# A change to a kernel

A Trainium2 kernel in raw Bass. Each change is traced through the code before it is run; then its result is given, and at the end why.

## The inputs

From the reference program:

~~~python
D_MODEL = 1024
BATCH = 1
SEQ = 1024
DEPTH = 2
GRID_W = 64
CTX_LEN = 256
Q_BLOCK = 128
ROPE_BASE = 10000.0
RMS_EPS = 1e-6
LN_EPS = 1e-5
MLA_HEADS = 8
MLA_Q_LORA = 384
MLA_KV_LORA = 256
MLA_NOPE = 64
MLA_ROPE = 32
MLA_V = 64
MLA_QK = MLA_NOPE + MLA_ROPE
MLA_SCALE = MLA_QK ** -0.5
HEAD_DIM = 64
GQA_HEADS = 8
GQA_KV_HEADS = 2
GQA_GROUP = GQA_HEADS // GQA_KV_HEADS
GQA_SCALE = HEAD_DIM ** -0.5
MIX_WIDTH = MLA_HEADS * MLA_V + GQA_HEADS * HEAD_DIM
IN_SPLITS = (MLA_Q_LORA,
             MLA_Q_LORA + MLA_KV_LORA,
             MLA_Q_LORA + MLA_KV_LORA + MLA_ROPE,
             MLA_Q_LORA + MLA_KV_LORA + MLA_ROPE + GQA_HEADS * HEAD_DIM,
             MLA_Q_LORA + MLA_KV_LORA + MLA_ROPE + (GQA_HEADS + GQA_KV_HEADS) * HEAD_DIM)
IN_COLS = MLA_Q_LORA + MLA_KV_LORA + MLA_ROPE + (GQA_HEADS + 2 * GQA_KV_HEADS) * HEAD_DIM
N_GROUPS = 4
EXPERTS_PER_GROUP = 8
N_EXPERTS = N_GROUPS * EXPERTS_PER_GROUP
TOP_K = 2
D_FF_EXPERT = 512
MOE_BLOCK = 128
def setup_inputs(seed: int = 0) -> dict:
    key = jax.random.key(seed)
    ks = jax.random.split(key, 26)
    f32 = jnp.float32
    L, D = DEPTH, D_MODEL
    def nrm(k, shape, scale):
        return jax.random.normal(k, shape, f32) * scale
    return {
        "x": nrm(ks[0], (BATCH, SEQ, D), 1.0),
        "c": nrm(ks[1], (BATCH, D), 1.0),
        "ctx": nrm(ks[2], (BATCH, CTX_LEN, D), 1.0),
        "c_ctx": nrm(ks[3], (D,), 1.0),
        "w_ada": nrm(ks[4], (L, D, 6 * D), D ** -0.5),
        "b_ada": nrm(ks[5], (L, 6 * D), 0.02),
        "w_in": nrm(ks[6], (L, D, IN_COLS), D ** -0.5),
        "g_q_a": 1.0 + nrm(ks[7], (L, MLA_Q_LORA), 0.02),
        "w_q_b": nrm(ks[8], (L, MLA_Q_LORA, MLA_HEADS * MLA_QK), MLA_Q_LORA ** -0.5),
        "g_kv_a": 1.0 + nrm(ks[9], (L, MLA_KV_LORA), 0.02),
        "w_kv_b": nrm(ks[10], (L, MLA_KV_LORA, MLA_HEADS * (MLA_NOPE + MLA_V)), MLA_KV_LORA ** -0.5),
        "g_gqa_q": 1.0 + nrm(ks[11], (L, HEAD_DIM), 0.02),
        "g_gqa_k": 1.0 + nrm(ks[12], (L, HEAD_DIM), 0.02),
        "w_o": nrm(ks[13], (L, MIX_WIDTH, D), MIX_WIDTH ** -0.5 * BETA),
        "ln1_g": 1.0 + nrm(ks[14], (L, D), 0.02),
        "ln1_b": nrm(ks[15], (L, D), 0.02),
        "w_router_grp": nrm(ks[16], (L, D, N_GROUPS), D ** -0.5),
        "b_router_grp": nrm(ks[17], (L, N_GROUPS), 0.01),
        "w_router_exp": nrm(ks[18], (L, D, N_EXPERTS), D ** -0.5),
        "b_router_exp": nrm(ks[19], (L, N_EXPERTS), 0.01),
        "w_gate": nrm(ks[20], (L, N_EXPERTS, D, D_FF_EXPERT), D ** -0.5),
        "w_up": nrm(ks[21], (L, N_EXPERTS, D, D_FF_EXPERT), D ** -0.5),
        "w_down": nrm(ks[22], (L, N_EXPERTS, D_FF_EXPERT, D), D_FF_EXPERT ** -0.5 * BETA),
        "ln2_g": 1.0 + nrm(ks[23], (L, D), 0.02),
        "ln2_b": nrm(ks[24], (L, D), 0.02),
    }
def setup_inputs(seed=0):
    import zlib
    import numpy as np
    out = dict(_drawn_inputs(seed))
    spreads = {}
    factors = {'ctx': 4.284,
     'g_q_a': 8.0,
     'g_kv_a': 8.0,
     'g_gqa_q': 8.0,
     'g_gqa_k': 8.0,
     'b_router_grp': 8.0,
     'b_router_exp': 6.266}
    for name, (base, spread) in spreads.items():
        noise = np.random.default_rng([zlib.crc32(name.encode()), seed]).standard_normal(out[name].shape)
        drawn = base * np.exp(spread * noise) if base else spread * noise
        out[name] = __import__('jax').numpy.asarray(drawn.astype(out[name].dtype))
    for name, factor in factors.items():
        out[name] = (out[name] * factor).astype(out[name].dtype)
    return out
~~~

## The kernel

This version passes the check below. Parts that the changes do not touch are left out, as marked.

~~~python
import numpy as np
import concourse.bass as bass
from concourse import mybir
from contextlib import ExitStack, contextmanager
F32 = mybir.dt.float32
I32 = mybir.dt.int32
F32R = mybir.dt.float32r
ALU = mybir.AluOpType
ACT = mybir.ActivationFunctionType
AX = mybir.AxisListType
P = 128
D = 1024
SEQ = 1024
CTX = 256
DEPTH = 2
KC = D // P
CT = CTX // P
LT = SEQ // P
NT = CT + LT
# ... lines 20 to 23 left out
H_MLA, QLORA, KVLORA, NOPE, ROPE, VD = 8, 384, 256, 64, 32, 64
# ... lines 25 to 34 left out
NGRP, PER, NE, TOPK, FF = 4, 8, 32, 2, 512
ALPHA = (2.0 * DEPTH) ** 0.25
# ... lines 37 to 42 stand in the diff
    def __init__(self, eng, sem):
        self.eng, self.sem, self.base, self.n = eng, sem, 0, 0
    def start(self, base):
        self.base, self.n = base, 0
    def step(self, ins):
# ... lines 48 to 50 left out
    def link(self, ins):
        self.eng.wait_ge(self.sem, self.step(ins) + 1)
@contextmanager
def semaphores(nc):
    got = []
    def new(name, start=1):
        got.append(nc.alloc_semaphore(name))
        if start:
            nc.sync.sem_inc(got[-1], start)
        return got[-1]
# ... lines 61 to 136 stand in the diff
        def sb(name, shape, dt=F32):
            return cx.enter_context(nc.sbuf_tensor(f"{name}{layer}", shape, dt))
        def sem(name, start=1):
            return new_semaphore(f"{name}{layer}", start)
        w_in = sb("w_in", [P, KC, Z_ALL])
        w_q = sb("w_q", [P, QLORA // P, H_MLA * QK])
        w_kv = sb("w_kv", [P, KVLORA // P, H_MLA * (NOPE + VD)])
        g_col = sb("g_col", [P, 5])
        g_row = sb("g_row", [P, G_ALL, HD])
        mod = sb("mod", [P, 2, 2, KC])
        modt = sb("modt", [P, NT, 2, KC])
        xt = sb("xt", [P, D])
# ... lines 149 to 155 left out
        qaT = sb("qaT", [P, 5, P])
# ... lines 157 to 169 left out
        v = sb("v", [P, (H_MLA + H_KV) * VD])
        rope_mla = sb("rope_mla", [P, NT, 2, ROPE])
# ... lines 172 to 178 stand in the diff
        z_full, z_out = sem("z_full"), sem("z_out")
        z_act, norm_in, norm_out, qa_ready = sem("z_act"), sem("norm_in"), sem("norm_out"), sem("qa_ready")
        up_full, up_act, up_dve = sem("up_full"), sem("up_act"), sem("up_dve")
        modt_ready, q_stored, eps_added = sem("modt_ready"), sem("q_stored"), sem("eps_added")
        g_hi, t_loaded = sem("g_hi"), sem("t_loaded")
        dve_step, act_step, pool_step = sem("dve_step"), sem("act_step"), sem("pool_step")
        block = cx.enter_context(nc.Block())
# ... lines 186 to 196 stand in the diff
                for n in range(2):
                    sp.dma_start(S["q_mla"][bass.ds(t, 1), n].rearrange("a p h n -> p (a h) n"),
                                 qT[n][:, :, :].bitcast(F32)).then_inc(q_stored, 16)
                    sp.dma_start(S["k_mla"][n, :, :, bass.ds(t * P, P)], kT[n][:, :, :].bitcast(F32)).then_inc(q_stored, 16)
                sp.dma_start(S["q_gqa"][bass.ds(t, 1)].rearrange("a p h n -> p (a h) n"), gqT[:, :, :].bitcast(F32)).then_inc(q_stored, 16)
                sp.dma_start(S["k_gqa"][:, :, bass.ds(t * P, P)], gkT[:, :, :].bitcast(F32)).then_inc(q_stored, 16)
# ... lines 203 to 247 stand in the diff
                act.wait_ge(t_full, g + 2)
                act.wait_ge(z_full, 3 * t + 1)
                for k in range(4):
                    ins = nc.scalar.activation(hT[:, k, :], tp[0][:, k, :], ACT.Identity,
# ... lines 252 to 257 stand in the diff
                act.wait_ge(z_act, t + 2)
                act.wait_ge(z_out, 2 * t + 2)
# ... lines 260 to 269 left out
            def part_b1(t, g):
                act.wait_ge(t_full, g + 4)
                act.wait_ge(up_full, 4 * t + 1)
                nc.scalar.activation(qaT[:, 0:3, :], tp[0][:, 0:3, :], ACT.Copy).then_inc(freed[0], 1)
                for n in range(2):
                    act.wait_ge(up_full, 4 * t + n + 2)
# ... lines 276 to 282 stand in the diff
                                     kv[:, :, NOPE:NOPE + VD], ACT.Copy).then_inc(up_act, 1)
                act.wait_ge(dve_step, PRE + A2 + 6 + t * (A2 + B1) + 1)
                nc.scalar.activation(gq2[:, :, 0, :], g_tok[:, 0:H_GQA, :], ACT.Copy)
                nc.scalar.activation(gk2[:, 0, :, :, :], g_tok[:, H_GQA:G_ALL, :].unsqueeze(2).to_broadcast([P, H_KV, 2, HD]),
                                     ACT.Copy).then_inc(g_hi, 1)
            def part_b2(t, g):
                act.wait_ge(q_stored, 16 * NST * t + 1)
                for n, dst in enumerate((kT, kT, qT, qT)):
                    act.wait_ge(t_full, g + 5 + n + 1)
                    h0 = 4 * (n % 2)
                    nc.scalar.activation(dst[0][:, h0:h0 + 4, :], tp[n % 2][0:QK, :, :], ACT.Copy).then_inc(hi_done, 1)
                act.wait_ge(t_full, g + 10)
# ... lines 295 to 311 stand in the diff
        @block.vector
        def _(dve):
            ch = Chain(dve, dve_step)
            def turn(dst, src, heads, half, table, tile):
                w = 4 * half
                cos = table[:, bass.ds(tile, 1), 0, :].to_broadcast([P, heads, w])
                sin = table[:, bass.ds(tile, 1), 1, :].to_broadcast([P, heads, w])
                a, b = r_a[:, 0:heads, 0:w], r_b[:, 0:heads, 0:w]
                ch.step(nc.vector.tensor_tensor(a, src, cos, ALU.mult))
                for part in range(2):
                    for h in range(2):
                        o, i = part * 2 * half + h * half, part * 2 * half + (1 - h) * half
                        last = ch.step(nc.vector.tensor_tensor(b[:, :, o:o + half], src[:, :, i:i + half],
                                                               sin[:, :, o:o + half], ALU.mult))
                dve.wait_ge(dve_step, last + 1)
                ch.link(nc.vector.tensor_tensor(dst, a, b, ALU.add))
            def part_a1(t, g):
                dve.wait_ge(t_full, g + 3)
                dve.wait_ge(z_full, 3 * t + 1)
                for k in range(4, KC):
                    ins = nc.vector.tensor_scalar(hT[:, k, :], tp[1][:, k - 4, :],
                                                  modt[:, bass.ds(t, 1), 1, k:k + 1].rearrange("p a b -> p (a b)"),
                                                  modt[:, bass.ds(t, 1), 0, k:k + 1].rearrange("p a b -> p (a b)"),
                                                  ALU.mult, ALU.add)
                ins.then_inc(freed[1], 1)
            def part_b1(t, g):
                dve.wait_ge(t_full, g + 5)
                dve.wait_ge(up_full, 4 * t + 1)
                nc.vector.tensor_copy(qaT[:, 3:5, :], tp[1][:, 0:2, :]).then_inc(freed[1], 1)
                turn(g_tok[:, :, :], gn[:, :, :], G_ALL, HD // 4, rope_gqa, t)
                dve.wait_ge(up_act, 3 * t + 3)
# ... lines 343 to 349 stand in the diff
                                      kv[:, :, NOPE:NOPE + VD]).then_inc(up_dve, 1)
                ch.step(nc.vector.tensor_copy(v[:, 8 * VD:10 * VD], vg[:, :]))
                dve.wait_ge(g_hi, t + 2)
                ch.step(nc.vector.tensor_tensor(gq2[:, :, 1, :], g_tok[:, 0:H_GQA, :], gq2[:, :, 0, :].bitcast(F32), ALU.subtract))
                ch.step(nc.vector.tensor_tensor(gk2[:, 1, :, :, :], g_tok[:, H_GQA:G_ALL, :].unsqueeze(2).to_broadcast([P, H_KV, 2, HD]),
                                                gk2[:, 0, :, :, :].bitcast(F32), ALU.subtract))
                ch.link(nc.vector.tensor_copy(k_tok[:, :, NOPE:QK],
                                              q_tok[:, H_MLA:H_MLA + 1, NOPE:QK].to_broadcast([P, H_MLA, ROPE])))
            def part_a2(t):
# ... lines 359 to 364 left out
                nc.vector.tensor_reduce(ms[:, 2:2 + G_ALL], sq[:, :, :], AX.X, ALU.add).then_inc(norm_in, 1)
# ... lines 366 to 371 left out
            def part_b2(t, g):
                dve.wait_ge(q_stored, 16 * NST * t + 1)
                for n, dst in enumerate((kT, kT, qT, qT)):
                    h0 = 4 * (n % 2)
                    dve.wait_ge(hi_done, 4 * t + n + 2)
                    nc.vector.tensor_tensor(dst[1][:, h0:h0 + 4, :], tp[n % 2][0:QK, :, :],
                                            dst[0][:, h0:h0 + 4, :].bitcast(F32), ALU.subtract).then_inc(freed[n % 2], 1)
                dve.wait_ge(t_full, g + 11)
# ... lines 380 to 386 stand in the diff
                                            GQA_SCALE, None, ALU.mult))
            ch.step(nc.vector.tensor_copy(g_row[:, H_GQA:G_ALL, :], r_a[:, 1:2, :].to_broadcast([P, H_KV, HD])))
            dve.wait_ge(w_loaded, 49)
            dve.wait_ge(t_loaded, 33)
            for k in range(3):
                ch.step(nc.vector.tensor_scalar(w_q[:, k, :], w_q[:, k, :], g_col[:, k:k + 1], None, ALU.mult))
            for k in range(2):
# ... lines 394 to 405 stand in the diff
            ch.start(PRE + (NT - 1) * (A2 + B1))
            part_a2(NT - 1)
            part_b1(NT - 1, 2 + TG * (NT - 1) - 2)
            part_b2(NT - 1, 2 + TG * (NT - 1) - 2)
        @block.tensor
        def _(pe):
            ident = C["ident"]
            def bank_free(b, n):
                pe.wait_ge(freed[b], n + 1)
            def part_x(t, taken):
                pe.wait_ge(x_loaded, 16 * (t + 1) + 1)
# ... lines 417 to 447 left out
            def part_up(t, taken):
                bank_free(0, taken + 1)
                HW = 4 * QK
                for n in range(2):
                    if n == 0:
                        pe.wait_ge(up_act, 3 * t + 1)
                        pe.wait_ge(up_dve, t + 1)
                    for k in range(3):
                        ins = nc.tensor.matmul(up[:, n, 0:HW], qaT[:, k, :], w_q[:, k, n * HW:(n + 1) * HW],
# ... lines 457 to 467 stand in the diff
                pe.wait_ge(dve_step, PRE + A2 + B1 + t * (A2 + B1) + 1)
                pe.wait_ge(up_act, 3 * t + 4)
                pe.wait_ge(up_dve, t + 2)
                gg = gq2[:, :, :, :].bitcast(F32).rearrange("p h a d -> p (h a d)")
                kk = gk2[:, :, :, :, :].bitcast(F32).rearrange("p a h b d -> p (a h b d)")
                groups([[(k_tok[:, h, :], QK) for h in range(4)], [(k_tok[:, h, :], QK) for h in range(4, 8)],
# ... lines 474 to 487 stand in the diff
                part_z(t, 1)
# ... lines 489 to 501 left out
def attention(nc, S, C, KV, layer, tiles, kb, name):
# ... lines 503 to 510 left out
    with ExitStack() as cx:
        new_semaphore = cx.enter_context(semaphores(nc))
        def sb(n, shape, dt=F32):
            return cx.enter_context(nc.sbuf_tensor(f"{n}_{name}{layer}", shape, dt))
        def sem(n, start=1):
            return new_semaphore(f"{n}_{name}{layer}", start)
# ... lines 517 to 526 left out
        tp = cx.enter_context(nc.psum_tensor(f"tp_{name}{layer}", [P, 4, P], F32))
# ... lines 528 to 530 left out
        t_full, t_dve, t_act = sem("t_full"), sem("t_dve"), sem("t_act")
# ... lines 532 to 534 left out
        block = cx.enter_context(nc.Block())
# ... lines 536 to 596 left out
                    ins = nc.tensor.transpose(tp[:, k - lo, :], pr[:, n % 2, k * P:(k + 1) * P], C["ident"][:, :])
# ... lines 598 to 687 left out
                    ins = nc.vector.tensor_scalar(diag[:, i, :], C["ident"][:, :], rinv[:, i:i + 1], None, ALU.mult)
# ... lines 689 to 711 left out
        def _(pool):
            with pool.Fori(0, turns) as t:
                for unit in range(UNITS):
                    pool.wait_ge(o_out, UNITS * t + unit + 2)
                    for a in range(2):
                        pool.dma_start(S["o_s"][bass.ds(2 * t + (first + a), 1), :, unit, :].rearrange("a p n -> p (a n)"),
                                       ot[:, a, :]).then_inc(o_stored, 16)
                    pool.wait_ge(o_stored, 32 * (UNITS * t + unit + 1))
                    pool.sem_inc(o_left, 1)
# ... lines 721 to 734 left out
def mix_and_route(nc, A, S, C, LG, layer, stream):
# ... lines 736 to 739 left out
    with ExitStack() as cx:
        new_semaphore = cx.enter_context(semaphores(nc))
        def sb(n, shape):
            return cx.enter_context(nc.sbuf_tensor(f"mr_{n}_{name}", shape, F32))
        def sem(n, start=1):
            return new_semaphore(f"mr_{n}_{name}", start)
# ... lines 746 to 750 left out
        xt = sb("xt", [P, D])
# ... lines 752 to 761 left out
        tp = [cx.enter_context(nc.psum_tensor(f"mr_tp{b}_{name}", [P, 4, P], F32)) for b in range(2)]
        mp = cx.enter_context(nc.psum_tensor(f"mr_mp_{name}", [P, D], F32))
        rp = cx.enter_context(nc.psum_tensor(f"mr_rp_{name}", [P, 512], F32))
        w_loaded, v_loaded, o_loaded, x_loaded = sem("w_loaded"), sem("v_loaded", 0), sem("o_loaded"), sem("x_loaded")
        t_full, t_act, t_dve = sem("t_full"), sem("t_act"), sem("t_dve")
# ... lines 767 to 770 left out
        block = cx.enter_context(nc.Block())
        STEPS = 9
        def row(ap, t):
            return ap.rearrange("(t p) n -> t p n", p=P)[bass.ds(t + first, 1)].rearrange("a p n -> p (a n)")
        @block.sync
        def _(sp):
            def load(t):
                sp.dma_start(ot[:, :, :], S["o_s"][bass.ds(t + first, 1)].rearrange("a p c n -> p (a c) n")).then_inc(o_loaded, 16)
            load(0)
            sp.dma_start(w_o[:, :, :], A["w_o"][layer].rearrange("(a p) n -> p a n", p=P)).then_inc(w_loaded, 16)
            with sp.Fori(1, n_tiles) as t:
                sp.wait_ge(o_taken, t + 1)
                load(t)
        @block.gpsimd
        def _(pool):
            for n, part in enumerate((2, 3, 4)):
                c0 = layer * 6 * D + part * D
                pool.dma_start(bc[:, n, :], S["ada"][stream, c0:c0 + D].partition_broadcast(P)).then_inc(v_loaded, 16)
            pool.dma_start(bc[:, 3, :], A["ln1_g"][layer].partition_broadcast(P)).then_inc(v_loaded, 16)
            pool.dma_start(bc[:, 4, :], A["ln1_b"][layer].partition_broadcast(P)).then_inc(v_loaded, 16)
            pool.dma_start(w_r[:, :, 0:NGRP], A["w_router_grp"][layer].rearrange("(a p) n -> p a n", p=P)).then_inc(v_loaded, 16)
            pool.dma_start(w_r[:, :, NGRP:NR], A["w_router_exp"][layer].rearrange("(a p) n -> p a n", p=P)).then_inc(v_loaded, 16)
            pool.dma_start(b_r[:, 0:NGRP], A["b_router_grp"][layer].partition_broadcast(P)).then_inc(v_loaded, 16)
            pool.dma_start(b_r[:, NGRP:NR], A["b_router_exp"][layer].partition_broadcast(P)).then_inc(v_loaded, 16)
            with pool.Fori(0, n_tiles) as t:
                pool_rstd(nc, pool, C, mv, veps, rstd, mv_ready, eps_done, rstd_ready, t)
        @block.scalar
        def _(act):
# ... lines 799 to 802 left out
            def take_h(t):
# ... lines 804 to 810 stand in the diff
                act.wait_ge(h_ready, t + 2)
                act.dma_start(row(S["h_s"], t), h[:, :]).then_inc(out_stored, 16)
            load_x(0)
            take_o(0)
            with act.Fori(1, n_tiles) as t:
                take_o(t)
                act.wait_ge(x1_ready, t + 1)
                load_x(t)
# ... lines 819 to 829 left out
                        ins = nc.tensor.transpose(tp[b][:, k, :], src[:, bass.ts(4 * b + k, P)], C["ident"][:, :])
# ... lines 831 to 857 left out
        def _(dve):
# ... lines 859 to 862 left out
            def norm(t):
# ... lines 864 to 897 left out
def routing(nc, S, C, R, layer):
# ... lines 899 to 902 left out
    with ExitStack() as cx:
        new_semaphore = cx.enter_context(semaphores(nc))
        def sb(n, shape, dt=F32):
            return cx.enter_context(nc.sbuf_tensor(f"rt_{n}{layer}", shape, dt))
        def sem(n, start=1):
            return new_semaphore(f"rt_{n}{layer}", start)
# ... lines 909 to 934 left out
        h_loaded, step, shifted, exps = sem("h_loaded"), sem("step"), sem("shifted"), sem("exps")
        cnt_ready, prefix_done = sem("cnt_ready"), sem("prefix_done")
        idx_ready, scattered, tables = sem("idx_ready"), sem("scattered", 0), sem("tables")
        block = cx.enter_context(nc.Block())
        LG = R["lg"][:, t0:NT, :]
        @block.sync
        def _(sp):
            for k, tile in T.items():
                sp.dma_start(tile[(slice(None),) * len(tile.shape)], C["dram"][k]).then_inc(tables, 16)
            sp.dma_start(h[:, :, :], S["h_s"][t0 * P:NT * P, :].rearrange("(t p) n -> p t n", p=P)).then_inc(h_loaded, 16)
        @block.scalar
        def _(act):
            act.wait_ge(shifted, 2)
            nc.scalar.activation(ex[:, :, :], ex[:, :, :], ACT.Exp).then_inc(exps, 1)
            act.wait_ge(shifted, 3)
            nc.scalar.activation(e2[:, :], e2[:, :], ACT.Exp).then_inc(exps, 1)
        @block.tensor
        def _(pe):
            pe.wait_ge(cnt_ready, 2)
            for j in range(nt):
                for i in range(j):
                    nc.tensor.matmul(pp[:, j * NE:(j + 1) * NE], C["ones"][:, :], cnt[:, i, :], start=(i == 0), stop=False)
                nc.tensor.matmul(pp[:, j * NE:(j + 1) * NE], C["tri"][:, :], cnt[:, j, :], start=(j == 0), stop=True)
            for i in range(nt):
                ins = nc.tensor.matmul(tt[:, 0:NE], C["ones"][:, :], cnt[:, i, :], start=(i == 0), stop=(i == nt - 1))
            ins.then_inc(prefix_done, 1)
# ... lines 961 to 997 left out
            ch.link(V.tensor_tensor(R["wt"][:, 0, 0:nt], m[:, :], pstar[:, :], ALU.mult))
            ch.link(V.tensor_tensor(R["wt"][:, 1, 0:nt], R["wt"][:, 0, 0:nt], e2[:, :], ALU.mult))
# ... lines 1000 to 1024 left out
        def _(pool):
            pool.wait_ge(h_loaded, 17)
            for k in range(TOPK):
                pool.wait_ge(idx_ready, k + 2)
                for t in range(nt):
                    pool.indirect_dma_start(S["xb"][:, :], bass.IndirectOffsetOnAxis(R["idx"][:, k, t:t + 1], 0),
                                            h[:, t, :], None, bounds_check=S["xb"].shape[0] - 1).then_inc(scattered, 16)
            pool.wait_ge(scattered, 16 * TOPK * nt)
# ... lines 1033 to 1037 left out
        new_semaphore = cx.enter_context(semaphores(nc))
        def sb(n, shape):
            return cx.enter_context(nc.sbuf_tensor(f"ex_{n}{layer}", shape, F32))
        def sem(n, start=1):
            return new_semaphore(f"ex_{n}{layer}", start)
# ... lines 1043 to 1045 left out
        xb = sb("xb", [P, 2, D])
# ... lines 1047 to 1057 left out
        x_loaded = [sem(f"x_loaded{u}", 0) for u in range(2)]
        x_turned, xT_act, xT_dve = sem("x_turned"), sem("xT_act"), sem("xT_dve")
        g_full, u_full, y_full = ([sem(f"{n}_full{u}") for u in range(2)] for n in "guy")
        silu_done, hm_ready, h_turned, hT_ready = sem("silu_done"), sem("hm_ready"), sem("h_turned"), sem("hT_ready")
        y_act, y_dve, y_stored, y_left = sem("y_act"), sem("y_dve"), sem("y_stored", 0), sem("y_left", 2)
        block = cx.enter_context(nc.Block())
# ... lines 1064 to 1066 left out
        def _(sp):
            n = filled(sp)
            with sp.Fori(0, turns) as i:
                for u in range(2):
                    b = 2 * i + u
                    with sp.If(b < n):
                        e = sp.value_load(R["blk"][0:1, bass.ds(b + 1, 1)], min_val=0, max_val=NE - 1)
                        w = [A[k][layer][bass.ds(e, 1)].rearrange("e (a p) n -> p (e a) n", p=P) for k in ("w_gate", "w_up", "w_down")]
                        sp.wait_ge(g_full[u], i + 1)
                        sp.dma_start(wg[:, u], w[0]).then_inc(g_loaded[u], 16)
                        sp.wait_ge(u_full[u], i + 1)
                        sp.dma_start(wu[:, u], w[1]).then_inc(u_loaded[u], 16)
                        sp.wait_ge(y_full[u], i + 1)
                        sp.dma_start(wd[:, u], w[2]).then_inc(d_loaded[u], 16)
# ... lines 1081 to 1107 left out
                        ins = nc.tensor.transpose(tx[k][:, c, :], xb[:, u, bass.ts(4 * k + c, P)], C["ident"][:, :])
# ... lines 1109 to 1131 left out
                            ins = nc.tensor.transpose(th[:, c, :], hm[:, bass.ts(c, P)], C["ident"][:, :])
# ... lines 1133 to 1181 left out
def combine(nc, A, S, C, R, layer, out):
    last = layer == DEPTH - 1
    t0 = CT if last else 0
    nt = NT - t0
    with ExitStack() as cx:
        new_semaphore = cx.enter_context(semaphores(nc))
        def sb(n, shape):
            return cx.enter_context(nc.sbuf_tensor(f"cb_{n}{layer}", shape, F32))
        def sem(n, start=1):
            return new_semaphore(f"cb_{n}{layer}", start)
        y = [sb(f"y{k}", [P, nt, D]) for k in range(TOPK)]
        bc = sb("bc", [P, 4, D])
        xt = sb("xt", [P, D])
# ... lines 1195 to 1201 left out
        gathered, w_loaded, x_loaded = [sem(f"gathered{t}", 0) for t in range(nt)], sem("w_loaded"), sem("x_loaded")
        steps, mv_ready, eps_done, rstd_ready = sem("steps"), sem("mv_ready"), sem("eps_done"), sem("rstd_ready")
        x_used, x2_ready, out_stored = sem("x_used"), sem("x2_ready"), sem("out_stored")
        block = cx.enter_context(nc.Block())
        STEPS = 7
        @block.gpsimd
        def _(pool):
            for t in range(nt):
                for k in range(TOPK):
                    pool.indirect_dma_start(y[k][:, t, :], None, S["xb"][:, :],
                                            bass.IndirectOffsetOnAxis(R["idx"][:, k, t:t + 1], 0),
                                            bounds_check=S["xb"].shape[0] - 1).then_inc(gathered[t], 16)
            for t in range(nt):
                pool_rstd(nc, pool, C, mv, veps, rstd, mv_ready, eps_done, rstd_ready, t)
        @block.sync
        def _(sp):
            c0 = layer * 6 * D + 5 * D
            sp.dma_start(bc[:, 0, :], S["ada"][0, c0:c0 + D].partition_broadcast(P)).then_inc(w_loaded, 16)
            sp.dma_start(bc[:, 1, :], S["ada"][1, c0:c0 + D].partition_broadcast(P)).then_inc(w_loaded, 16)
            sp.dma_start(bc[:, 2, :], A["ln2_g"][layer].partition_broadcast(P)).then_inc(w_loaded, 16)
            sp.dma_start(bc[:, 3, :], A["ln2_b"][layer].partition_broadcast(P)).then_inc(w_loaded, 16)
            xs = S["x_s"].rearrange("(t p) n -> t p n", p=P)
            dst = (out[0] if last else S["x_s"]).rearrange("(t p) n -> t p n", p=P)
            with sp.Fori(0, nt) as t:
                sp.wait_ge(x_used, t + 1)
                sp.dma_start(xt[:, :], xs[bass.ds(t + t0, 1)].rearrange("a p n -> p (a n)")).then_inc(x_loaded, 16)
                sp.wait_ge(x2_ready, t + 2)
                sp.dma_start(dst[bass.ds(t, 1)].rearrange("a p n -> p (a n)"), x2[:, :]).then_inc(out_stored, 16)
            sp.wait_ge(out_stored, 16 * nt + 1)
# ... lines 1231 to 1260 left out
def backbone(nc, A, consts, out, stop=None):
    S = {}
    def dram(name, shape):
        S[name] = nc.dram_tensor(name, shape, F32, kind="Internal").ap()
# ... lines 1265 to 1274 left out
    with ExitStack() as cx:
        C = {k: cx.enter_context(nc.sbuf_tensor(f"c_{k}", list(consts[k].shape), F32)) for k in CONSTS}
        C["dram"] = consts
        C["xb_zeroed"] = cx.enter_context(nc.semaphore("xb_zeroed"))
        R = {"lg": cx.enter_context(nc.sbuf_tensor("logits", [P, NT, NGRP + NE], F32)),
             "wt": cx.enter_context(nc.sbuf_tensor("weights", [P, TOPK, NT], F32)),
             "idx": cx.enter_context(nc.sbuf_tensor("slots", [P, TOPK, NT], I32)),
             "blk": cx.enter_context(nc.sbuf_tensor("blocks", [P, NB + 3], I32))}
        loaded = cx.enter_context(nc.semaphore("consts_loaded"))
        with nc.Block() as block:
            @block.sync
            def _(sp):
                for k in CONSTS:
                    n = len(consts[k].shape)
# ... lines 1289 to 1297 stand in the diff
                projections(nc, A, S, C, layer)
            if stop == "proj":
                return S
            with ExitStack() as kx:
                new_semaphore = kx.enter_context(semaphores(nc))
                KV = {"k_mla": [kx.enter_context(nc.sbuf_tensor(f"k_mla{n}_{layer}", [QK, H_MLA, NT * P], F32R)) for n in range(2)],
                      "k_gqa": kx.enter_context(nc.sbuf_tensor(f"k_gqa{layer}", [P, 2 * H_KV, NT * P], F32R)),
                      "v": kx.enter_context(nc.sbuf_tensor(f"v_all{layer}", [P, NT, (H_MLA + H_KV) * VD], F32)),
                      "k_loaded": [new_semaphore(f"k_loaded{j}_{layer}") for j in range(H_MLA // 2 + 1)],
                      "v_loaded": new_semaphore(f"v_loaded{layer}"), "fresh": True}
# ... lines 1308 to 1358 left out
def kernel(**inputs):
# ... lines 1360 to 1362 left out
    arrays, A, consts = {}, {}, {}
    for name in _INS:
        a = np.ascontiguousarray(inputs[name])
        arrays[f"in_{name}"] = a
        A[name] = nc.dram_tensor(f"in_{name}", a.shape, mybir.dt.from_np(a.dtype), kind="ExternalInput").ap()
    for name, a in constants().items():
        arrays[f"const_{name}"] = a
        consts[name] = nc.dram_tensor(f"const_{name}", a.shape, F32, kind="ExternalInput").ap()
# ... lines 1371 to 1374 left out
~~~

## The check

Each version is built for the chip and then run in the instruction-level simulator with its race detector on. The run must end, and the outputs must be finite and agree with the reference within bounds. A version can fail by a data race, a semaphore race, a deadlock, NaN or inf, wrong values, a read of memory that it has not written, or a refusal by the build. The simulator fills memory that was never written with NaN and refuses most reads of bytes that still belong to an earlier tile. The race detector takes semaphore waits and drains, with what follows from them, as order. Queue order serves between TensorE's matmuls and transposes, except in the row-tile case below; on another engine it does not order a compute instruction's write after an earlier compute instruction's read, whatever the distance. It also counts as data races, when nothing orders them, two engines on one PSUM bank and 32-partition quadrant, reads included; two matmuls from different row tiles of one tiling mode into one bank and quadrant; and two Pool instructions in which different Q7 cores both read or both write the same 16 partitions, the cores being counted from each operand's start partition. A wait on an engine's compute instruction covers its earlier compute instructions. Most reads of SBUF or PSUM bytes last written under another tensor's name are refused, padding included.

## Change 1, to the kernel above

~~~diff
--- before.py
+++ after.py
@@ -37,6 +37,8 @@
 BIG = 1.0e30
 def n_blocks(tiles):
     return (tiles * P * TOPK + NE * (P - 1)) // P
+AD_N, AD_Q, AD_K, AD_BUF = 1024, 256, 2, 4
+AD_STEPS = DEPTH * 6 * D // AD_N
 NB = n_blocks(NT)
 NBP = NB + NB % 2
 class Chain:
@@ -61,76 +63,9 @@
     yield new
     nc.clear_and_free_semaphores(got)
     nc.all_engine_barrier()
-def modulation(nc, A, S):
-    NW, BUF = 512, 3
-    with ExitStack() as cx:
-        new_semaphore = cx.enter_context(semaphores(nc))
-        wt = cx.enter_context(nc.sbuf_tensor("ada_w", [P, BUF, KC, NW], F32))
-        ccol = cx.enter_context(nc.sbuf_tensor("ada_c", [P, 2, KC], F32))
-        scol = cx.enter_context(nc.sbuf_tensor("ada_silu", [P, KC, 2], F32))
-        brow = cx.enter_context(nc.sbuf_tensor("ada_bias", [2, DEPTH * 6 * D], F32))
-        row = cx.enter_context(nc.sbuf_tensor("ada_row", [2, DEPTH * 6 * D], F32))
-        ps = cx.enter_context(nc.psum_tensor("ada_ps", [P, BUF, NW], F32))
-        w_full = [new_semaphore(f"ada_w_full{u}") for u in range(BUF)]
-        small = new_semaphore("ada_small_loaded")
-        silu_done = new_semaphore("ada_silu_done")
-        mm_done = new_semaphore("ada_mm_done")
-        evac = new_semaphore("ada_evacuated")
-        stored = new_semaphore("ada_stored")
-        copied = new_semaphore("stream_copied")
-        per = 6 * D // NW // BUF
-        block = cx.enter_context(nc.Block())
-        @block.sync
-        def _(sp):
-            for layer in range(DEPTH):
-                w = A["w_ada"][layer].rearrange("(p a) n -> p a n", a=KC)
-                with sp.Fori(0, per) as i:
-                    for u in range(BUF):
-                        if layer:
-                            sp.wait_ge(mm_done, (i + layer * per - 1) * BUF + u + 2)
-                            sp.dma_start(wt[:, u], w[:, :, bass.ds((i * BUF + u) * NW, NW)]).then_inc(w_full[u], 16)
-                        else:
-                            sp.wait_ge(mm_done, i * BUF + 1)
-                            sp.dma_start(wt[:, u], w[:, :, bass.ds((i * BUF + u) * NW, NW)]).then_inc(w_full[u], 16)
-            sp.wait_ge(evac, DEPTH * per * BUF + 1)
-            sp.dma_start(S["ada"][:, :], row[:, :]).then_inc(stored, 16)
-            sp.wait_ge(stored, 17)
-        @block.scalar
-        def _(act):
-            act.dma_start(ccol[:, 0, :], A["c_ctx"].rearrange("(p a) -> p a", a=KC)).then_inc(small, 16)
-            act.dma_start(ccol[:, 1, :], A["c"][0].rearrange("(p a) -> p a", a=KC)).then_inc(small, 16)
-            act.dma_start(brow[:, :], A["b_ada"].rearrange("l n -> (l n)").partition_broadcast(2)).then_inc(small, 16)
-            act.dma_start(S["x_s"][0:CTX, :], A["ctx"][0]).then_inc(copied, 16)
-            act.dma_start(S["x_s"][CTX:CTX + SEQ, :], A["x"][0]).then_inc(copied, 16)
-            act.wait_ge(small, 49)
-            nc.scalar.activation(scol[:, :, :].rearrange("p a s -> p s a"), ccol[:, :, :], ACT.Silu).then_inc(silu_done, 1)
-            act.wait_ge(copied, 33)
-        @block.tensor
-        def _(pe):
-            pe.wait_ge(silu_done, 2)
-            for layer in range(DEPTH):
-                with pe.Fori(0, per) as i:
-                    for u in range(BUF):
-                        pe.wait_ge(w_full[u], (i + layer * per + 1) * 16 + 1)
-                        if layer:
-                            pe.wait_ge(evac, (i + layer * per - 1) * BUF + u + 2)
-                        else:
-                            pe.wait_ge(evac, i * BUF + 1)
-                        for k in range(KC):
-                            last = nc.tensor.matmul(ps[0:2, u, :], scol[:, k, :], wt[:, u, k, :],
-                                                    start=(k == 0), stop=(k == KC - 1))
-                        last.then_inc(mm_done, 1)
-        @block.vector
-        def _(dve):
-            dve.wait_ge(small, 49)
-            for layer in range(DEPTH):
-                with dve.Fori(0, per) as i:
-                    for u in range(BUF):
-                        dve.wait_ge(mm_done, (i + layer * per) * BUF + u + 2)
-                        cols = bass.ds((i * BUF + u) * NW + layer * 6 * D, NW)
-                        nc.vector.tensor_tensor(row[:, cols], ps[0:2, u, :], brow[:, cols], ALU.add).then_inc(evac, 1)
 def projections(nc, A, S, C, layer):
     last_layer = layer == DEPTH - 1
+    first_layer = layer == 0
     ZW = Z_ALL // 3
     with ExitStack() as cx:
         new_semaphore = cx.enter_context(semaphores(nc))
@@ -172,7 +107,17 @@
         rope_gqa = sb("rope_gqa", [P, NT, 2, HD])
         tp = [cx.enter_context(nc.psum_tensor(f"tp{b}_{layer}", [P, 4, P], F32)) for b in range(2)]
         zp = cx.enter_context(nc.psum_tensor(f"zp{layer}", [P, 3, 512], F32))
-        up = cx.enter_context(nc.psum_tensor(f"up{layer}", [P, 3, 512], F32))
+        up = cx.enter_context(nc.psum_tensor(f"up{layer}", [P, 2, 512], F32))
+        if first_layer:
+            ad_w = sb("ad_w", [P, AD_BUF, AD_K, AD_N])
+            ad_row = sb("ad_row", [P, AD_STEPS, AD_Q])
+            ad_c = sb("ad_c", [P, 2, KC])
+            ad_silu = sb("ad_silu", [P, KC, 32])
+            adp = cx.enter_context(nc.psum_tensor(f"adp{layer}", [P, 512], F32))
+            ad_full = [sem(f"ad_w_full{q}_") for q in range(AD_BUF)]
+            ad_used, ad_out = sem("ad_used"), sem("ad_out")
+            ad_small, ad_bias, ad_clear, silu_done = sem("ad_small"), sem("ad_bias"), sem("ad_clear"), sem("silu_done")
+            mod_turned, mod_taken, ad_stored = sem("mod_turned"), sem("mod_taken"), sem("ad_stored")
         w_loaded, x_loaded = sem("w_loaded"), sem("x_loaded")
         prep = sem("prep", 0)
         t_full, freed, hi_done = sem("t_full"), [sem("freed0"), sem("freed1")], sem("hi_done")
@@ -186,11 +131,13 @@
         PRE, A2, B1 = 8, 5, 16
         TG = 12
         NST = 7
+        NPREP = 64 if first_layer else 128
+        def ad_piece(step, q):
+            at = step * AD_N
+            w = A["w_ada"][at // (6 * D)].rearrange("(p a) n -> p a n", a=KC)
+            return w[:, q * AD_K:(q + 1) * AD_K, at % (6 * D):at % (6 * D) + AD_N]
         @block.sync
         def _(sp):
-            def load_x(t):
-                sp.dma_start(xt[:, :], S["x_s"].rearrange("(t p) n -> t p n", p=P)[bass.ds(t, 1)]
-                             .rearrange("a p n -> p (a n)")).then_inc(x_loaded, 16)
             def store(t, ends=0):
                 for b in range(2):
                     sp.wait_ge(freed[b], 1 + 6 * t + 6 - ends + 1)
@@ -203,45 +150,74 @@
                 sp.dma_start(S["v_s"].rearrange("(t p) n -> t p n", p=P)[bass.ds(t, 1)]
                              .rearrange("a p n -> p (a n)"), v[:, :]).then_inc(q_stored, 16)
             w = A["w_in"][layer].rearrange("(a p) n -> p a n", p=P)
-            load_x(0)
+            if first_layer:
+                for q in range(AD_BUF):
+                    sp.dma_start(ad_w[:, q], ad_piece(0, q)).then_inc(ad_full[q], 16)
             sp.dma_start(rope_mla[:, :, :, :], C["dram"]["rope_mla"]).then_inc(t_loaded, 16)
             sp.dma_start(rope_gqa[:, :, :, :], C["dram"]["rope_gqa"]).then_inc(t_loaded, 16)
             sp.dma_start(w_in[:, :, :], w).then_inc(w_loaded, 16)
             sp.dma_start(w_q[:, :, :], A["w_q_b"][layer].rearrange("(a p) n -> p a n", p=P)).then_inc(w_loaded, 16)
             sp.dma_start(w_kv[:, :, :], A["w_kv_b"][layer].rearrange("(a p) n -> p a n", p=P)).then_inc(w_loaded, 16)
-            sp.wait_ge(t_full, 3)
-            load_x(1)
             store(0)
             with sp.Fori(2, NT) as t:
-                sp.wait_ge(t_full, 2 + TG * (t - 2) + 3)
-                load_x(t)
                 store(t - 1)
             store(NT - 1, 1)
+            if first_layer:
+                sp.wait_ge(ad_out, AD_STEPS + 1)
+                ada = S["ada"].rearrange("s (i j n) -> s i j n", j=4, n=AD_Q)
+                for j in range(4):
+                    sp.dma_start(ada[:, :, j, :], ad_row[32 * j:32 * j + 2, :, :]).then_inc(ad_stored, 16)
+                sp.wait_ge(ad_stored, 65)
             sp.wait_ge(q_stored, 16 * NST * NT + 1)
         @block.gpsimd
         def _(pool):
+            if first_layer:
+                nc.gpsimd.memset(ad_silu[:, :, :], 0.0).then_inc(ad_clear, 1)
+                nc.gpsimd.memset(ad_row[:, :, :], 0.0).then_inc(ad_clear, 1)
+                pool.wait_ge(ad_clear, 3)
+                bias = A["b_ada"].rearrange("l n -> (l n)").rearrange("(i j n) -> j i n", j=4, n=AD_Q)
+                for j in range(4):
+                    pool.dma_start(ad_row[32 * j:32 * j + 2, :, :], bias[j].partition_broadcast(2)).then_inc(ad_bias, 16)
+                for q in range(AD_BUF):
+                    pool.wait_ge(ad_used, q + 2)
+                    pool.dma_start(ad_w[:, q], ad_piece(1, q)).then_inc(ad_full[q], 16)
             with nc.allow_non_contiguous_dma(reason="a few thousand column entries"):
-                for s in range(2):
-                    for n, part in enumerate((0, 1)):
-                        o = layer * 6 * D + part * D
-                        pool.dma_start(mod[:, s, n, :], S["ada"][s, o:o + D].rearrange("(a p) -> p a", p=P)).then_inc(prep, 16)
+                if not first_layer:
+                    for s in range(2):
+                        for n, part in enumerate((0, 1)):
+                            o = layer * 6 * D + part * D
+                            pool.dma_start(mod[:, s, n, :], S["ada"][s, o:o + D].rearrange("(a p) -> p a", p=P)).then_inc(prep, 16)
                 pool.dma_start(g_col[:, 0:3], A["g_q_a"][layer].rearrange("(a p) -> p a", p=P)).then_inc(prep, 16)
                 pool.dma_start(g_col[:, 3:5], A["g_kv_a"][layer].rearrange("(a p) -> p a", p=P)).then_inc(prep, 16)
             pool.dma_start(r_a[:, 0, :], A["g_gqa_q"][layer].partition_broadcast(P)).then_inc(prep, 16)
             pool.dma_start(r_a[:, 1, :], A["g_gqa_k"][layer].partition_broadcast(P)).then_inc(prep, 16)
-            if layer == 0:
-                nc.gpsimd.memset(C["zeros"][:, :], 0.0).then_inc(pool_step, 1)
-                pool.wait_ge(pool_step, 2)
-                pool.dma_start(S["xb"].rearrange("(b p) n -> p b n", p=P),
-                               C["zeros"][:, :].unsqueeze(1).to_broadcast([P, NBP + 3, D])).then_inc(C["xb_zeroed"], 16)
-            with pool.Fori(0, NT) as t:
+            def norm(t):
                 pool.wait_ge(norm_in, t + 2)
                 pool.wait_ge(act_step, 2 * t + 3)
                 nc.gpsimd.tensor_tensor(ms[:, :], ms[:, :], C["eps"][:, 0:2 + G_ALL], ALU.add).then_inc(eps_added, 1)
                 pool.wait_ge(eps_added, t + 2)
                 nc.gpsimd.tensor_tensor(rstd[:, :], ms[:, :], C["mhalf"][:, 0:2 + G_ALL], ALU.pow).then_inc(norm_out, 1)
-            if layer == 0:
-                pool.wait_ge(C["xb_zeroed"], 16)
+            if not first_layer:
+                with pool.Fori(0, NT) as t:
+                    norm(t)
+            else:
+                def ad_load(step):
+                    for q in range(AD_BUF):
+                        pool.wait_ge(ad_used, AD_BUF * (step - 1) + q + 2)
+                        pool.dma_start(ad_w[:, q], ad_piece(step, q)).then_inc(ad_full[q], 16)
+                nc.gpsimd.memset(C["zeros"][:, :], 0.0).then_inc(pool_step, 1)
+                pool.wait_ge(pool_step, 2)
+                rows = S["xb"].rearrange("(b p) n -> p b n", p=P)
+                share = -(-(NBP + 3) // NT)
+                ad_load(2)
+                for t in range(NT):
+                    if t + 1 < NT:
+                        ad_load(t + 3)
+                    norm(t)
+                    a, b = share * t, min(share * (t + 1), NBP + 3)
+                    if a < b:
+                        pool.dma_start(rows[:, a:b, :], C["zeros"][:, :].unsqueeze(1).to_broadcast([P, b - a, D])).then_inc(C["xb_zeroed"], 16)
+                pool.wait_ge(C["xb_zeroed"], 16 * -(-(NBP + 3) // share))
         @block.scalar
         def _(act):
             def part_a1(t, g):
@@ -252,6 +228,14 @@
                                                bias=modt[:, bass.ds(t, 1), 0, k:k + 1].rearrange("p a b -> p (a b)"),
                                                scale=modt[:, bass.ds(t, 1), 1, k:k + 1].rearrange("p a b -> p (a b)"))
                 ins.then_inc(freed[0], 1)
+            def load_x(t):
+                if first_layer:
+                    src = A["ctx"][0] if isinstance(t, int) and t < CT else A["x"][0]
+                    at = t if isinstance(t, int) and t < CT else t - CT
+                else:
+                    src, at = S["x_s"], t
+                act.dma_start(xt[:, :], src.rearrange("(t p) n -> t p n", p=P)[bass.ds(at, 1)]
+                              .rearrange("a p n -> p (a n)")).then_inc(x_loaded, 16)
             def part_a2(t):
                 act.wait_ge(z_full, 3 * t + 2)
                 nc.scalar.activation(z[:, 0:ZW], zp[:, 0, 0:ZW], ACT.Copy).then_inc(z_act, 1)
@@ -276,7 +260,7 @@
                     nc.scalar.activation(q_tok[:, 4 * n:4 * n + 4, :], up[:, n, 0:4 * QK].rearrange("p (h d) -> p h d", h=4),
                                          ACT.Copy, scale=MLA_SCALE).then_inc(up_act, 1)
                 act.wait_ge(up_full, 4 * t + 4)
-                kv = up[:, 2, :].rearrange("p (h d) -> p h d", h=4)
+                kv = up[:, 0, :].rearrange("p (h d) -> p h d", h=4)
                 nc.scalar.activation(k_tok[:, 0:4, 0:NOPE], kv[:, :, 0:NOPE], ACT.Copy)
                 act.wait_ge(q_stored, 16 * NST * t + 1)
                 nc.scalar.activation(v[:, 0:4 * VD].rearrange("p (h d) -> p h d", h=4),
@@ -295,17 +279,36 @@
                 nc.scalar.activation(gqT[:, 0:4, :], tp[0][:, :, :], ACT.Copy).then_inc(freed[0], 1)
                 act.wait_ge(t_full, g + 12)
                 nc.scalar.activation(gkT[:, 0:2, :], tp[0][:, 0:2, :], ACT.Copy).then_inc(freed[0], 1)
-            act.wait_ge(prep, 128)
+            if first_layer:
+                with nc.allow_non_contiguous_dma(reason="two vectors in columns"):
+                    act.dma_start(ad_c[:, 0, :], A["c_ctx"].rearrange("(p a) -> p a", a=KC)).then_inc(ad_small, 16)
+                    act.dma_start(ad_c[:, 1, :], A["c"][0].rearrange("(p a) -> p a", a=KC)).then_inc(ad_small, 16)
+            load_x(0)
+            if first_layer:
+                act.wait_ge(ad_small, 33)
+                act.wait_ge(ad_clear, 2)
+                nc.scalar.activation(ad_silu[:, :, 0:2].rearrange("p a s -> p s a"), ad_c[:, :, :], ACT.Silu).then_inc(silu_done, 1)
+                act.wait_ge(mod_taken, 2)
+            else:
+                act.wait_ge(prep, NPREP)
             nc.scalar.activation(modt[:, 0:CT], mod[:, 0:1].to_broadcast([P, CT, 2, KC]), ACT.Copy)
             nc.scalar.activation(modt[:, CT:NT], mod[:, 1:2].to_broadcast([P, LT, 2, KC]), ACT.Copy).then_inc(modt_ready, 1)
             act.wait_ge(dve_step, PRE + 1)
             part_a1(0, 0)
-            with act.Fori(1, NT) as t:
+            act.wait_ge(t_full, 3)
+            load_x(1)
+            def tile(t):
                 g = 2 + TG * (t - 1)
                 part_a1(t, g)
+                if not isinstance(t, int):
+                    act.wait_ge(t_full, g + 3)
+                    load_x(t + 1)
                 part_a2(t - 1)
                 part_b1(t - 1, g)
                 part_b2(t - 1, g)
+            with act.Fori(1, NT - 1) as t:
+                tile(t)
+            tile(NT - 1)
             part_a2(NT - 1)
             part_b1(NT - 1, 2 + TG * (NT - 1) - 2)
             part_b2(NT - 1, 2 + TG * (NT - 1) - 2)
@@ -343,7 +346,7 @@
                 r = q_tok[:, :, NOPE:QK]
                 turn(r, r, H_MLA + 1, ROPE // 4, rope_mla, t)
                 dve.wait_ge(up_full, 4 * t + 5)
-                kv = up[:, 0, :].rearrange("p (h d) -> p h d", h=4)
+                kv = up[:, 1, :].rearrange("p (h d) -> p h d", h=4)
                 nc.vector.tensor_copy(k_tok[:, 4:8, 0:NOPE], kv[:, :, 0:NOPE])
                 dve.wait_ge(q_stored, 16 * NST * t + 1)
                 nc.vector.tensor_copy(v[:, 4 * VD:8 * VD].rearrange("p (h d) -> p h d", h=4),
@@ -380,7 +383,23 @@
                 nc.vector.tensor_copy(gqT[:, 4:8, :], tp[1][:, :, :]).then_inc(freed[1], 1)
                 dve.wait_ge(t_full, g + 13)
                 nc.vector.tensor_copy(gkT[:, 2:4, :], tp[1][:, 0:2, :]).then_inc(freed[1], 1)
-            dve.wait_ge(prep, 128)
+            def ad_take(step):
+                if not first_layer:
+                    return
+                dve.wait_ge(ad_used, AD_BUF * (step + 1) + 1)
+                row = ad_row[:, bass.ds(step, 1), :].rearrange("p a n -> p (a n)")
+                nc.vector.tensor_tensor(row, adp[:, 0:AD_Q], row, ALU.add).then_inc(ad_out, 1)
+            if first_layer:
+                dve.wait_ge(ad_bias, 65)
+                ad_take(0)
+                ad_take(1)
+                dve.wait_ge(mod_turned, 2)
+                for s in range(2):
+                    for n in range(2):
+                        ins = nc.vector.tensor_copy(mod[:, s, n, :].rearrange("p (j m) -> p j m", m=2),
+                                                    tp[0][:, 2 * n:2 * n + 2, :].rearrange("p m (j s) -> p j m s", j=4)[:, :, :, s])
+                ins.then_inc(mod_taken, 1)
+            dve.wait_ge(prep, NPREP)
             dve.wait_ge(modt_ready, 2)
             ch.step(nc.vector.tensor_scalar(modt[:, :, 1, :], modt[:, :, 1, :], 1.0, None, ALU.add))
             ch.step(nc.vector.tensor_scalar(g_row[:, 0:H_GQA, :], r_a[:, 0:1, :].to_broadcast([P, H_GQA, HD]),
@@ -394,12 +413,14 @@
                 ch.step(nc.vector.tensor_scalar(w_kv[:, k, :], w_kv[:, k, :], g_col[:, 3 + k:4 + k], None, ALU.mult))
             assert ch.n == PRE
             part_a1(0, 0)
+            ad_take(2)
             with dve.Fori(1, NT) as t:
                 g = 2 + TG * (t - 1)
                 ch.start((t - 1) * (A2 + B1) + PRE)
                 part_a1(t, g)
                 part_a2(t - 1)
                 assert ch.n == A2
+                ad_take(t + 2)
                 part_b1(t - 1, g)
                 assert ch.n == A2 + B1
                 part_b2(t - 1, g)
@@ -457,11 +478,10 @@
                                                start=(k == 0), stop=(k == 2))
                     ins.then_inc(up_full, 1)
                 bank_free(1, taken + 1)
-                for n, b in ((0, 2), (1, 0)):
-                    if n == 1:
-                        pe.wait_ge(up_act, 3 * t + 2)
+                for n in range(2):
+                    pe.wait_ge(up_act, 3 * t + n + 2)
                     for k in range(2):
-                        ins = nc.tensor.matmul(up[:, b, :], qaT[:, 3 + k, :], w_kv[:, k, n * 512:(n + 1) * 512],
+                        ins = nc.tensor.matmul(up[:, n, :], qaT[:, 3 + k, :], w_kv[:, k, n * 512:(n + 1) * 512],
                                                start=(k == 0), stop=(k == 1))
                     ins.then_inc(up_full, 1)
             def part_heads(t, taken, between=None):
@@ -474,14 +494,37 @@
                            [(q_tok[:, h, :], QK) for h in range(4)], [(q_tok[:, h, :], QK) for h in range(4, 8)],
                            [(gg[:, bass.ts(j, P)], P) for j in range(4)], [(gg[:, bass.ts(j, P)], P) for j in range(4, 8)],
                            [(kk[:, bass.ts(j, P)], P) for j in range(2)], [(kk[:, bass.ts(j, P)], P) for j in range(2, 4)]], taken, between)
+            def part_ad(step):
+                if not first_layer:
+                    return
+                pe.wait_ge(ad_out, step + 1)
+                for q in range(AD_BUF):
+                    pe.wait_ge(ad_full[q], 16 * (step + 1) + 1)
+                    for k in range(q * AD_K, (q + 1) * AD_K):
+                        for j in range(4):
+                            ins = nc.tensor.matmul(adp[32 * j:32 * j + 32, 0:AD_Q], ad_silu[:, k, :],
+                                                   ad_w[:, q, k % AD_K, j * AD_Q:(j + 1) * AD_Q],
+                                                   start=(k == 0), stop=(k == KC - 1))
+                    ins.then_inc(ad_used, 1)
+            if first_layer:
+                pe.wait_ge(silu_done, 2)
+                part_ad(0)
+                part_ad(1)
+                pe.wait_ge(ad_out, 3)
+                for n in range(2):
+                    for m in range(2):
+                        ins = nc.tensor.transpose(tp[0][:, 2 * n + m, :], ad_row[:, n, m * P:(m + 1) * P], ident[:, :])
+                ins.then_inc(mod_turned, 1)
             pe.wait_ge(dve_step, PRE + 1)
             pe.wait_ge(w_loaded, 49)
             part_x(0, 0)
+            part_ad(2)
             for n in range(3):
                 part_z(0, n, 0 if n == 0 else None)
             with pe.Fori(1, NT) as t:
                 taken = 1 + 6 * (t - 1)
                 part_x(t, taken)
+                part_ad(t + 2)
                 part_z(t, 0, taken)
                 part_b1(t - 1, taken + 1)
                 part_up(t - 1, taken + 1)
@@ -804,7 +847,11 @@
                 act.wait_ge(t_full, 2 * t + 2)
                 nc.scalar.activation(hT[:, 0:4, :], tp[0][:, :, :], ACT.Copy).then_inc(t_act, 1)
             def load_x(t):
-                act.dma_start(xt[:, :], row(S["x_s"], t)).then_inc(x_loaded, 16)
+                if layer == 0:
+                    src = A["ctx" if stream == 0 else "x"][0].rearrange("(t p) n -> t p n", p=P)[bass.ds(t, 1)].rearrange("a p n -> p (a n)")
+                else:
+                    src = row(S["x_s"], t)
+                act.dma_start(xt[:, :], src).then_inc(x_loaded, 16)
             def store(t):
                 act.wait_ge(x1_ready, t + 2)
                 act.dma_start(row(S["x_s"], t), x1[:, :]).then_inc(out_stored, 16)
@@ -1289,9 +1336,6 @@
                     at = (slice(None),) * n
                     sp.dma_start(C[k][at], consts[k]).then_inc(loaded, 16)
                 sp.wait_ge(loaded, 16 * len(CONSTS))
-        modulation(nc, A, S)
-        if stop == "ada":
-            return S
         for layer in range(DEPTH):
             with nc.sbuf_tensor(f"zeros{layer}", [P, D if layer == 0 else 8], F32) as zeros:
                 C["zeros"] = zeros
~~~

### Trace

1. Hunks in order.
 - Constants AD_N=1024, AD_Q=256, AD_K=2, AD_BUF=4; AD_STEPS = 2*6*1024/1024 = 12.
 - `modulation` is removed, with its copy of ctx and x into `S["x_s"]` and its store to `S["ada"]`.
 - `up` goes from 3 banks to 2; layer 0 gains `ad_w`, `ad_row`, `ad_c`, `ad_silu`, PSUM `adp` and new semaphores.
 - NPREP and `ad_piece` are added; `load_x` leaves SP.
 - SP loads step 0 of the weights and stores `ad_row` to `S["ada"]`.
 - Pool clears, loads bias and steps 1 to 11, skips `mod` in layer 0, unrolls the norm loop and zeroes xb in shares.
 - ACT takes `load_x` and the Silu; its kv reads use `up[:, 0]`.
 - DVE kv reads use `up[:, 1]`; `ad_take` and the `mod` copies are added.
 - PE: kv matmuls go to `up[:, n]`; `part_ad` and four transposes are added.
 - `mix_and_route` reads x from the inputs in layer 0; the call of `modulation` goes.

2. Space. PSUM: `tp` 2 banks, `zp` 3, `up` 2, `adp` 1, which is 8 of 8. SBUF adds 32768+12288+1024+64 = 46144 bytes in layer 0. Many tensors are in left-out lines, so the total cannot be formed. The printed weights (`w_in` 46080, `w_q` 9216, `w_kv` 8192) and the sizes visible in use leave no sign of reaching about 208 KiB.

3. Is every byte of `ad_silu` and `ad_row` written before it is read? Pool memsets both whole, raising `ad_clear` from 1 to 2, then 3. ACT waits 2 and writes columns 0:2 of `ad_silu`; both increments are Pool's, in its order, and the first covers `ad_silu`. PE waits `silu_done` 2, which follows that wait, so the zero columns are ordered too. Bias DMAs start after `ad_clear` 3; DVE waits `ad_bias` 65 = 1 + 4*16. `bias[j]` is [12,256], broadcast to 2 partitions, matching `ad_row[32 * j:32 * j + 2, :, :]`. `ad_c` is waited at 33 = 1+32.

4. Do the `adp` matmuls destroy each other's accumulation? Each output is 32 partitions at 32j, one quadrant, with `start=(k == 0)`. The Trainium skill's PSUM page says that a first matmul clears bits for the bank times only the quadrants written, and that groups in different quadrants of a bank are independent. All use the full 128 contraction rows, so no two row tiles meet. M=32 fills each quadrant, so DVE's 128-partition read of `adp` finds written data.

5. Weight ring. Step 0 from SP brings `ad_full[q]` to 17; PE waits 16*(0+1)+1 = 17. Pool's step 1 piece q waits `ad_used` q+2, raised by the matmul that last reads piece q; PE then waits 33. Step 2 waits 4+q+2; step 11 waits 40+q+2. Pool issues step 2, then t+3 for t=0..8, giving 3..11; PE and DVE consume 0, 1, 2, then t+2 for t=1..9, also 3..11. One DMA per `ad_full[q]` is in flight at a time.

6. `adp` has one buffer. PE waits `ad_out >= step+1`; DVE waits `ad_used >= 4*(step+1)+1`: step 0 is 1 and 5, step 11 is 12 and 49. Write and read alternate, so no bank conflict arises. DVE's add takes one PSUM operand and one SBUF operand, which is legal.

7. Are the layer-0 `mod` values the right columns? Weights and c both use row p*8+a, so the contraction matches. Column 256j+n of a step lies on partition 32j+s. A transpose of `ad_row[:, n, m*P:(m+1)*P]` puts column 256j+128m+c at partition c, free 32j+s. `mod` wants entry a with column 128a+c, so a=2j+m, which is the copy's `p (j m)` against `p m (j s) -> p j m s`. Steps 0 and 1 are parts 0 and 1; s=0 is c_ctx, as before. PE waits `ad_out` 3 before the transposes; `mod_turned` and `mod_taken` carry the rest.

8. `tp[0]` is then reused by `part_x(0, 0)`. PE first waits `dve_step` PRE+1, and those DVE steps come after the `mod` copies, so the reads are finished. Neither `t_full` nor `freed` is touched by the prologue, so their counts stand. `prep` is 4*16 = 64 in layer 0 and 8*16 = 128 later, both equal to NPREP.

9. Does the startup close on itself? PE step 0 needs SP's loads and Silu; Pool's step 1 needs PE's step 0; PE's step 1 needs DVE's take of 0. DVE then waits `mod_turned`, ACT waits `mod_taken`, DVE waits `modt_ready` after ACT. No engine waits on a later act of its own.

10. Does Pool block in the loop? At t=0 it loads step 3 after `part_ad(2)`, which follows `part_x(0)` and needs no norm. Then `norm(0)` serves `part_a2(0)` in trip 1. PE's trip 1 needs step 3, issued before `norm(0)`. At t=5, load 8 needs `part_ad(7)` of trip 5, placed after `part_x(5)` and before anything of norm 5. At t=9 no load remains and `norm(9)` serves the tail. The order holds without a cycle.

11. x loads. ACT `load_x(1)` waits `t_full` 3. In trip t it waits g+3 and loads t+1: t=1 waits 5 and loads 2, the former SP value; t=8 waits 89 and loads 9. `tile(NT - 1)` loads none. Indices: 0 and 1 from ctx, then t+1-CT = 0..7 of x. Waiting g+3 before `part_a2` depends on PE's `part_x(t)`, whose banks were freed by the previous trip's ACT and DVE parts, so it completes. `xt` is rewritten only after the transposes.

12. Two `up` banks. `up_act` rises three times per tile. kv 0 enters bank 0 after 3t+2 (q half 0 copied out), kv 1 enters bank 1 after 3t+3. ACT reads bank 0 at `up_full` 4t+4, DVE bank 1 at 4t+5. The next tile's `part_up` first waits `up_act` 3t+1 and `up_dve` t+1, meaning both v copies, which follow the k copies, are done. ACT's q copies wait only for the q matmuls, so no cycle forms.

13. xb shares. NB = 6624//128 = 51, NBP = 52, so 55 rows of blocks; share = 6; ten DMAs, the last one block 54:55. The wait is 16*ceil(55/6) = 160, equal to the increments. The source memset is awaited by `pool_step` 2.

14. `S["ada"]`: SP waits `ad_out` 13, stores four [2,12,256] pieces with the same i, j, n split, and waits 65. Later readers are in later blocks. `S["x_s"]` in layer 0: the projections and `mix_and_route` now read inputs; stream 0 is ctx and `t` is local to the stream, as `row` adds `first`. The store of x1 writes the rows that `combine` reads. Lines 736 to 739 and 831 to 897 are left out; nothing printed reads `x_s` earlier.

15. Weighing. No printed line gives a race, a cycle or a wrong index. The riskiest new access is the reuse of `tp[0]` by the modulation transposes beside `part_x`, closed by `pe.wait_ge(dve_step, PRE + 1)`; next is the kv reuse of `up`, closed by `pe.wait_ge(up_act, 3 * t + n + 2)`. What remains open is the unseen SBUF total and builder acceptance. The forecast is a pass.

Verdict before the run: it passes the check (chance of passing: 83 in 100).

### Result

The version failed with a semaphore race.

~~~text
SemaphoreRace: Activation (I-360) waits for semaphore $110 ad_clear0 >= 2, which can be met by Pool (I-191) (incremented it to 1), Pool (I-192) (incremented it to 2) and also by Pool (I-191) (incremented it to 1), SP (I-78) (incremented it to 3): on hardware the wait may pass after either.
~~~

## Trying a fix

The message says that Activation's wait for `ad_clear` at 2 has two possible sources: both Pool increments, I-191 and I-192, or I-191 together with SP's I-78. `sem("ad_clear")` starts at 1 through `nc.sync.sem_inc`, an SP instruction. Pool issues its two counted memsets with no earlier wait, so in the reported run they bring the count to 1 and 2, and SP's start to 3. The count 2 in `act.wait_ge(ad_clear, 2)` means start plus first memset, but I-192 is ordered after neither this wait nor SP's increment. The change added this partial wait. A repair must make the counted set unique. All three increments total 3, the number that Pool itself awaits, so raising ACT's number suffices. The other added semaphores await their total or have later increments ordered behind counted ones.

~~~diff
--- before.py
+++ after.py
@@ -287,5 +287,5 @@
             if first_layer:
                 act.wait_ge(ad_small, 33)
-                act.wait_ge(ad_clear, 2)
+                act.wait_ge(ad_clear, 3)
                 nc.scalar.activation(ad_silu[:, :, 0:2].rearrange("p a s -> p s a"), ad_c[:, :, :], ACT.Silu).then_inc(silu_done, 1)
                 act.wait_ge(mod_taken, 2)
~~~

At 3 the wait needs SP's start and both memsets, and no fourth increment exists, so only one set can meet it. Neither memset depends on ACT, so the longer wait closes no cycle, and it costs no space. The first memset of `ad_silu` remains covered. The other start counts come out ordered through `silu_done`, `ad_full` and `ad_bias`. What weighs against a pass is a second race or a value fault that this early message hid. Chance of passing: 82 in 100.

The patched version stopped with an error in the simulator.

~~~text
RuntimeError: Attempt to update semaphore #109 ad_bias0 in software dma but it must start at 0 and instead its value is 1
~~~

### A second try, on top of the first

The first fault is gone: `ad_clear` is no longer named, and a second fault that it hid shows. Software DMA, issued from Pool, found `ad_bias0` at 1. The change made it with `sem("ad_bias")`, start 1, and raises it by Pool's four bias DMAs. The Trainium skill's DMA page asks for a semaphore at 0 at its first DMA use, and the printed `prep`, `v_loaded` and `gathered` start at 0. So `ad_bias` must start at 0 and be awaited at 4*16 = 64. The weight ring has the same slip: `ad_full[q]` starts at 1, SP's step 0 makes it 17, and Pool's step 1 uses it then. Start 0 alone would leave 16. SP therefore needs its own semaphores; Pool's eleven loads then give 16*step, with nothing moved between queues.

~~~diff
--- before.py
+++ after.py
@@ -115,7 +115,8 @@
             ad_silu = sb("ad_silu", [P, KC, 32])
             adp = cx.enter_context(nc.psum_tensor(f"adp{layer}", [P, 512], F32))
-            ad_full = [sem(f"ad_w_full{q}_") for q in range(AD_BUF)]
+            ad_full = [sem(f"ad_w_full{q}_", 0) for q in range(AD_BUF)]
+            ad_first = [sem(f"ad_w_first{q}_") for q in range(AD_BUF)]
             ad_used, ad_out = sem("ad_used"), sem("ad_out")
-            ad_small, ad_bias, ad_clear, silu_done = sem("ad_small"), sem("ad_bias"), sem("ad_clear"), sem("silu_done")
+            ad_small, ad_bias, ad_clear, silu_done = sem("ad_small"), sem("ad_bias", 0), sem("ad_clear"), sem("silu_done")
             mod_turned, mod_taken, ad_stored = sem("mod_turned"), sem("mod_taken"), sem("ad_stored")
         w_loaded, x_loaded = sem("w_loaded"), sem("x_loaded")
@@ -153,5 +154,5 @@
             if first_layer:
                 for q in range(AD_BUF):
-                    sp.dma_start(ad_w[:, q], ad_piece(0, q)).then_inc(ad_full[q], 16)
+                    sp.dma_start(ad_w[:, q], ad_piece(0, q)).then_inc(ad_first[q], 16)
             sp.dma_start(rope_mla[:, :, :, :], C["dram"]["rope_mla"]).then_inc(t_loaded, 16)
             sp.dma_start(rope_gqa[:, :, :, :], C["dram"]["rope_gqa"]).then_inc(t_loaded, 16)
@@ -391,5 +392,5 @@
                 nc.vector.tensor_tensor(row, adp[:, 0:AD_Q], row, ALU.add).then_inc(ad_out, 1)
             if first_layer:
-                dve.wait_ge(ad_bias, 65)
+                dve.wait_ge(ad_bias, 64)
                 ad_take(0)
                 ad_take(1)
@@ -500,5 +501,8 @@
                 pe.wait_ge(ad_out, step + 1)
                 for q in range(AD_BUF):
-                    pe.wait_ge(ad_full[q], 16 * (step + 1) + 1)
+                    if isinstance(step, int) and step == 0:
+                        pe.wait_ge(ad_first[q], 17)
+                    else:
+                        pe.wait_ge(ad_full[q], 16 * step)
                     for k in range(q * AD_K, (q + 1) * AD_K):
                         for j in range(4):
~~~

Every added semaphore that Pool's DMAs raise now starts at 0 and has no other source. PE waits 17 for step 0, 16 for step 1 and 176 for step 11, matching one load per step and piece. Pool still reloads only after `ad_used`, so no later increment is loose, and `silu_done` still orders PE behind SP's starts. Four more semaphores are used. The main risk is a further fault deeper in the run, since the last one stopped early. Chance of passing: 77 in 100.

The patched version passed the check.

The patched version passed, though it was not run on a chip. The new zero start and counts cure the software-DMA fault. ACT's wait for 3 makes `ad_clear` unambiguous by adding order: Silu now waits for the `ad_row` memset too. Splitting `ad_full` into `ad_first` and `ad_full` was not tested apart from the `ad_bias` change, so the run does not prove that it was needed.

## Why change 1 failed

A wait must not be satisfiable by different sets of increments, unless the uncounted one is ordered after the wait or after those counted. This comes from how the check judges semaphore waits. Before the change `ad_clear` did not exist, and `pool.wait_ge(pool_step, 2)` needed its total.

For `ad_clear` no harmful order existed. Either set contains the memset that ACT depends on. The Trainium skill's GPSIMD page has each core begin an instruction after finishing its share of the previous one, and completion needs all eight, so the second memset complete implies the first complete. The first patch therefore only satisfies the check: it mends no wrong read that a chip would have made.

The second rule is one of use: a semaphore raised by software DMA starts at 0. `prep` and `xb_zeroed` kept it before; the weight and bias loads then ran from SP and ACT.

The trace in hindsight. Step 3 went wrong. It wrote that the memsets raise "`ad_clear` from 1 to 2, then 3", and so took the initial 1 as already present. The printed `semaphores` helper shows that the 1 is an instruction on the SP queue, and the Pool block opens without a wait on SP. Setting 2 against a total of 3 would have exposed the second way to meet the wait.

Step 9 looked only for cycles, and no step asked whether a wait could be met by different increments, so step 15's "No printed line gives a race" was false.

The second fault sat in steps 3 and 5. The sums 65 = 1 + 4*16 and 17 are right as arithmetic, but neither step asked whether a Pool DMA may raise a semaphore that is not at 0 at its first use. The `0` in `prep = sem("prep", 0)` was the printed hint.

To carry over. When a semaphore is preset by one engine's `sem_inc` and another engine increments it more than once without first waiting on that preset, check whether a wait below the total can be met without the preset; give each such event its own semaphore, wait for the total, or order the increment that is not counted after the wait or after those that are. When a load moves to Pool's queue, start its semaphore at 0, share it with no other queue's loads, and recount the waits.
